# A change to a kernel

A Trainium2 kernel in raw Bass. Each change is traced through the code before it is run; then its result is given, and at the end why.

## The inputs

From the reference program:

~~~python
D_MODEL = 1024
BATCH = 1
SEQ = 512
DEPTH = 1
N_MEM = 256
A_HEADS = 4
A_HEAD_DIM = 64
A_V_DIM = 2 * A_HEAD_DIM
B_GROUPS = ((128, 1), (512, 4), (2048, 16))
B_HEADS_PER_GROUP = 4
B_HEAD_DIM = 128
C_HEADS = 4
C_HEAD_DIM = 128
N_BRANCHES = 3
BRANCH_WIDTH = 512
D_FF = -(-8 * D_MODEL // (3 * 256)) * 256
Q_BLOCK = 128
EPS = 1e-6
ALIBI_MAX_BIAS = 8.0
A_QK_COLS = A_HEADS * 2 * A_HEAD_DIM
A_V_COLS = A_HEADS * A_V_DIM
B_COLS = len(B_GROUPS) * B_HEADS_PER_GROUP * B_HEAD_DIM
C_Q_COLS = C_HEADS * C_HEAD_DIM
IN_SIZES = (A_QK_COLS, A_QK_COLS, A_V_COLS, B_COLS, B_COLS, B_COLS, C_Q_COLS)
D_IN = sum(IN_SIZES)
DEPTH_2 = 2
CHUNK = 64
D_MIX = D_MODEL
D_A = D_MIX // 2
D_B = D_MIX - D_A
HGRN_KDIM = 128
HGRN_HEADS = D_A // HGRN_KDIM
HGRN_VDIM = D_A // HGRN_HEADS
POOL_WINDOWS = (2, 4, 8, 16)
POOL_GROUPS = len(POOL_WINDOWS)
POOL_CH = D_B // POOL_GROUPS
D_IN_2 = 4 * D_A + D_B
D_FF_2 = ((8 * D_MODEL // 3) + 127) // 128 * 128
XA_HEADS = 4
def setup_inputs(seed=0):
    out = dict(first_inputs(seed))
    for name, value in second_inputs(seed + 1).items():
        if name != "x":
            out[name + "_2"] = value
    return out
def setup_inputs(seed=0):
    import zlib
    import numpy as np
    out = dict(_drawn_inputs(seed))
    spreads = {}
    factors = {'b_gate': 8.0,
     'a_q_norm': 4.396,
     'a_k_norm': 4.758,
     'a_lambda_k1': 8.0,
     'a_lambda_q2': 8.0,
     'a_subln': 4.902,
     'b_q_norm': 8.0,
     'b_k_norm': 8.0,
     'mem_norm': 8.0,
     'c_q_norm': 8.0,
     'c_k_norm': 8.0,
     'norm_ffn': 2.847,
     'xa_norm_2': 5.387,
     'mem_norm_2': 3.686,
     'ffn2_norm_2': 4.833}
    for name, (base, spread) in spreads.items():
        noise = np.random.default_rng([zlib.crc32(name.encode()), seed]).standard_normal(out[name].shape)
        drawn = base * np.exp(spread * noise) if base else spread * noise
        out[name] = __import__('jax').numpy.asarray(drawn.astype(out[name].dtype))
    for name, factor in factors.items():
        out[name] = (out[name] * factor).astype(out[name].dtype)
    return out
~~~

## The kernel

This version passes the check below. Parts that the changes do not touch are left out, as marked.

~~~python
import math
from contextlib import ExitStack
import numpy as np
import concourse.bass as bass
from concourse import mybir
P = 128
F32 = mybir.dt.float32
F32R = mybir.dt.float32r
U8 = mybir.dt.uint8
ACT = mybir.ActivationFunctionType
ALU = mybir.AluOpType
AX = mybir.AxisListType
T = 512
NT = T // P
# ... lines 15 to 18 left out
EPS = 1e-6
NHEAD = 4
# ... lines 21 to 24 left out
RING = 4
AHEAD = 2
LAMBDA_INIT = 0.8 - 0.6 * math.exp(0.0)
LAYERS = 2
KB = 1024
def column_plan():
    plan, at = {}, 0
# ... lines 32 to 42 left out
class Schedule:
    def __init__(self):
        self.steps = []
        self.units = []
        self.njobs = 0
        self.next_unit = 0
        self.nsq = 0
        self.sq_reader = {}
# ... lines 51 to 56 stand in the diff
            a["sq_free"] = self.sq_reader.get(a["sq"])
            self.nsq += 1
            self.sq_reader[a["sq"]] = (("hsum", a["id"]) if kind == "hsq" else
                                       ("xs" if kind == "refresh" else "ms", (a["n"], a["m"])))
        if kind in ("refresh", "memfresh") and a["m"] == 0:
            a["ssum_free"] = self.last_sum
        if kind in ("rstd", "rstdm"):
            self.last_sum = ("sum", (kind, a["n"]))
        self.steps.append((kind, a))
    def unit(self, name, l, tiles):
# ... lines 67 to 72 stand in the diff
        norms, self.norms = self.norms, []
        for kind, n in norms:
            self.step(kind, n=n)
        self.step("evac", j=j, tile0=tile0, nk=nk, **a)
        self.flush()
        return j
    def open_units(self, upto):
        while self.next_unit <= upto:
            self.step("unit", u=self.next_unit)
            self.next_unit += 1
    def column(self, name, l, column, /, **a):
        t0 = len(self.units) * UT
        self.unit(name, l, [(k, column) for k in a.get("rows", range(DC))])
        return self.job(t0, DC, **a)
    def flush(self):
# ... lines 88 to 93 stand in the diff
    state = [0, 0]
    def fill():
        state[1] += 1
        upto = len(work) * min(state[1], slots) // slots
        while state[0] < upto:
# ... lines 99 to 101 left out
def build_schedule():
    s = Schedule()
    step, column = s.step, s.column
    step("setup")
    for m in range(DC):
        step("refresh", n=0, m=m, gain="norm_mix")
    s.norms.append(("rstd", 0))
# ... lines 109 to 118 stand in the diff
    for h in range(NHEAD):
        for w, (c, g) in enumerate((("Q", "a_q_norm"), ("K", "a_k_norm"))):
            j = column("w_in", 0, 4 * w + h, rhs="x", n=T, evac="scale", dst=("A" + c, h), need=needx)
# ... lines 122 to 124 left out
            hnorm(("A" + c, h), ("A" + c, h), g, "halves", T, 64, [("evac", j)])
# ... lines 126 to 130 left out
        vturn(id=("A", h), src=("VT", h % 2), nt=NT, dst=("AV", h), need=("evac", j))
    gates = []
    def gate_chunk(n, m, dst, free=()):
        j = column("w_gate", 0, 8 * n + m, rhs="x", n=T, evac="scale", dst=dst, free=list(free))
        gates.append(dict(n=n, m=m, dst=dst, need=("evac", j)))
# ... lines 136 to 140 left out
    def attend(tiles, work, after_pv=None):
        nonlocal ntiles
        kind = tiles[0]["kind"]
        ahead = 1 if kind in "AB" else 2
        before = ntiles - 1
        fill = spread(work, 20 if kind == "X" else 2 * len(tiles))
        due = []
        def pv():
# ... lines 149 to 173 left out
        if kind not in "AB":
# ... lines 175 to 178 left out
    def bias(i):
        if i < 2 * NHEAD * NT:
            kind, rest = ("A", i) if i < NHEAD * NT else ("B", i - NHEAD * NT)
# ... lines 182 to 193 left out
    def b_jobs(h):
        out = []
        for g in range(3):
            for w, (c, gain) in enumerate((("Q", "b_q_norm"), ("K", "b_k_norm"))):
                def go(g=g, w=w, c=c, gain=gain):
                    dst = (f"B{c}{h % 2}", g)
                    free = [("score", b_tiles[h - 2][-1]["i"])] if h >= 2 else []
                    j = column("w_in", 0, 12 + 12 * w + 4 * g + h, rhs="x", n=T, evac="scale", dst=dst, free=free)
                    hnorm((f"B{c}{g}", h), dst, gain, "ones", T, P, [("evac", j)])
                out.append(go)
            def go(g=g):
                nv = 3 * h + g
                free = [("v", ("B", *divmod(nv - 2, 3)))] if nv >= 2 else [("v", ("A", 2 + nv))]
                j = column("w_in", 0, 36 + 4 * g + h, rhs="x", n=T, evac="scale", dst=("VT", nv % 2), free=free)
# ... lines 208 to 214 stand in the diff
               for h in range(NHEAD) for t in range(NT)]
    gates_a = [lambda m=m: gate_chunk(0, m, ("Y", m)) for m in range(DC)]
    first_b = b_jobs(0)
    gates_a[0]()
    attend(a_tiles, gates_a[1:] + first_b[:7],
# ... lines 220 to 229 stand in the diff
            j = column("w_in", 0, 48 + h, rhs="x", n=T, evac="scale", dst=("CQ", h))
            hnorm(("CQ", h), ("CQ", h), "c_q_norm", "ones", T, P, [("evac", j)])
# ... lines 232 to 238 stand in the diff
                + [lambda: s.norms.append(("rstdm", n))])
    for go in memory(0, 0, "mem_norm"):
# ... lines 241 to 244 left out
    needm = {k: [("ml", (0, k))] for k in range(DC)}
    for h in range(NHEAD):
# ... lines 247 to 249 left out
        j = column("w_mem_kv", 0, 4 + h, rhs="mem", n=NM, evac="scalem", dst=("VT", h % 2),
                   free=[("v", ("C", h - 2))] if h >= 2 else [("v", ("B", 3, 2))])
        vturn(id=("C", h), src=("VT", h % 2), nt=NM // P, dst=("CV", h), need=("evac", j))
# ... lines 253 to 280 left out
    for l in range(LAYERS):
# ... lines 282 to 285 left out
        def pair_jobs(pr):
            out = []
            for ws, hhs in (((0, 1), (0, 1)), ((2,), (0, 1)), ((3,), (0, 1))):
                for hh, w in [(hh, w) for hh in hhs for w in ws]:
                    h = 2 * pr + hh
                    c = ("HQ", "HF", None, "HG")[w]
                    def go(h=h, hh=hh, w=w, c=c):
# ... lines 293 to 296 left out
                        else:
                            free = [("v", (l, h - 2))] if h >= 2 else []
# ... lines 299 to 302 left out
        def pool_job(g):
            column("w_in_2", l, 16 + g, rhs="x", n=T, evac="scale", dst=("U", 0))
            step("poolsum", l=l, g=g)
        def pool_rest(g):
            step("pool", l=l, g=g)
            step("split", id=("M", l, 4 + g), src=("U", 1), dst=("MIX", 4 + g), need=[("pooled", (l, g))])
        def levels(pr, plan):
            for li in range(10):
# ... lines 311 to 328 stand in the diff
            first = norm_of(0)
            between()
# ... lines 331 to 333 left out
        step("poolload", l=l, after=("evac", s.njobs - 1))
# ... lines 335 to 361 left out
        def value_job(c):
            nonlocal needm
            free = [("v", vids[-2])] if len(vids) >= 2 else []
            vt = ("VT", len(vids) % 2)
# ... lines 366 to 373 left out
        levels(1, [[first_end, second_pair[7], second_sum] + memparts[:4], memparts[4:] + [memsum],
                   [kv[0], kv[1], second_end], kv[2:4],
                   [lambda: step("hsilu", l=l, pr=1, need=("hn", ("H", l, 1)))] + kv[4:6],
# ... lines 377 to 380 left out
        first_end()
        kv[14]()
# ... lines 383 to 389 stand in the diff
            j = column("w_out_2", l, m, rows=(4, 5, 6, 7, 0, 1, 2, 3), rhs="mix", n=T, evac="resid", m=m, c=1.0, need=need)
            step("refresh", n=norm, m=m, gain=f"xa_norm_2_{l}", need=("evac", j))
        s.norms.append(("rstd", norm))
        needx, jq = {k: [("xl", (norm, k))] for k in range(DC)}, {}
# ... lines 394 to 410 left out
        last = l == LAYERS - 1
# ... lines 412 to 418 left out
class Counts:
    def __init__(self, known=None):
        self.known = known
        self.now = {}
        self.at = {}
    def mark(self, name, key, n=1):
        self.now[name] = self.now.get(name, 0) + n
        self.at[(name, key)] = self.now[name]
    def value(self, name, key):
        if self.known is None:
# ... lines 429 to 438 stand in the diff
DMAS = ["d_cols", "d_consts", "d_masks", "d_mem", "d_reload", "d_poolw", "d_out"]
def program(nc, dram, counts):
    ctx = ExitStack()
    with ctx:
# ... lines 443 to 448 left out
        last = {}
        def sig(name, key=None):
            counts.mark(name, key)
            last[engine_of[name]] = (sems[name], counts.now[name])
            return sems[name], 1
        def on(name, key=None):
            return sems[name], counts.value(name, key)
# ... lines 456 to 468 left out
        X = fixed("x_res", [P, DC, T])
        xh_at = top[0]
        XH = fixed("x_hi", [P, DC, T], F32R)
        XL = fixed("x_lo", [P, DC, T], F32R)
# ... lines 473 to 475 left out
        SQ = fixed("sq", [P, 2, T])
        cols = fixed("cols", [P, NCOL])
        ones = fixed("ones", [P, P])
        halves = fixed("halves", [P, P])
        ident = fixed("ident", [P, P])
        masks = fixed("masks", [P, 7, P], U8)
        poolrec = fixed("poolrec", [P, 4, 16])
        small = fixed("small", [P, 96])
        arena = top[0]
        def area(name, kb, shape, dt=F32):
            size = int(np.prod(shape[1:])) * 4
            assert arena + kb * KB + size <= nc.sbuf_usable_end, (name, kb, size, nc.sbuf_usable_end - arena)
            return nc.alloc_sbuf_tensor_at(name, shape, dt, offset=arena + int(kb * KB))
        masks_f = area("masks_f", 98, [P, 7, P])
        AQ, AK, AV = (area(n, o, [P, NHEAD, T]) for n, o in (("a_q", 0), ("a_k", 8), ("a_v", 16)))
# ... lines 491 to 497 left out
        CQ = area("c_q", 24, [P, NHEAD, T])
        CK = area("c_k", 32, [P, NHEAD, NM])
        CV = area("c_v", 36, [P, NHEAD, NM])
# ... lines 501 to 509 left out
                return MRAW[:, m, :], MH, ML
            return MRAW2[m // 4][:, m % 4, :], MH2, ML2
        SP = area("probs", 70, [P, 2, 1024])
# ... lines 513 to 519 stand in the diff
        FG, FU, FS, FM = (area(n, o, [P, T]) for n, o in (("ffn_g", 88), ("ffn_u", 90), ("ffn_s", 92), ("ffn_m", 94)))
        HQ = [area(f"h_q{s}", o, [P, 2, T]) for s, o in ((0, 0), (1, 42))]
        HF = [area(f"h_f{s}", o, [P, 2, T]) for s, o in ((0, 4), (1, 46))]
# ... lines 523 to 528 left out
        A128 = area("h_a128", 36, [P, 2, 2, P])
        A256 = area("h_a256", 38, [P, 2, 2, 2 * P])
        HVT = area("hvt_sb", 58, [P, 2, T])
# ... lines 532 to 538 stand in the diff
        XK = area("x_k", 0, [P, DC, NM])
        XV = area("x_v", 24, [P, DC, NM])
        XOH, XOL = (area(n, o, [P, DC, T], F32R) for n, o in (("xo_hi", 32), ("xo_lo", 48)))
        YH, YL = (area(n, o, [P, DC, T], F32R) for n, o in (("y_hi", 32), ("y_lo", 48)))
        bufs = {"AQ": AQ, "AK": AK, "AV": AV, "AO": AO, "VT": VT, "GT": GT, "Y": X, "CQ": CQ, "CK": CK, "CV": CV,
                "BQ0": BQ[0], "BQ1": BQ[1], "BK0": BK[0], "BK1": BK[1], "BV0": BV[0], "BV1": BV[1],
                "HQ0": HQ[0], "HQ1": HQ[1], "HF0": HF[0], "HF1": HF[1], "HG0": HG[0], "HG1": HG[1],
                "HV0": HV[0], "HV1": HV[1], "HVT": HVT, "HO0": HO[0], "HO1": HO[1], "GC": GC, "U": UB, "XQ": XQ, "XK": XK, "XV": XV}
        parts = {"x": (XH, XL), "h": (HH, HL), "mem": (MH, ML), "mem2": (MH2, ML2), "OA": (OAH, OAL), "OB": (OBH, OBL),
                 "OC": (OCH, OCL), "mix": (MIXH, MIXL), "xo": (XOH, XOL), "y": (YH, YL)}
        def buf(where):
            return bufs[where[0]][:, where[1], :]
        def col(name, m=0):
            return cols[:, COLS[name][0] + m:COLS[name][0] + m + 1]
        def gain_of(name):
            base, _, m = name.partition(":")
            return col(base, int(m or 0))
        LAM = small[:, 4:5]
        def lb(l, m):
            return small[:, 28 + 8 * l + m:29 + 8 * l + m]
        def one_minus_lb(l, m):
# ... lines 560 to 566 stand in the diff
        TR = flat[:, 2 * T:4 * T]
# ... lines 568 to 573 stand in the diff
        jobs = [a for k, a in SCHEDULE.steps if k == "job"]
        def probs(a):
            return SP[:, a["i"] % 2, :] if a["kind"] in "AB" else SP4[:, a["i"] % SPS, :]
        def score_bank(a):
            return ((0, 1), S) if a["kind"] in "AB" else ((a["i"] % 2,), PS[:, a["i"] % 2, 0:NM])
# ... lines 579 to 583 left out
        def _(sp):
            def load(i, c):
                if not isinstance(i, int):
                    sp.wait_ge(sems["unit_free"], i * RING + (c - RING + 1))
                src = dram["weights"][bass.ds(i * RING + c, 1)].rearrange("a p n -> (a p) n")
                sp.dma_start(raw[c][:, :], src).then_inc(raw_landed[c], 16)
# ... lines 590 to 598 left out
            for u in range(NU // RING * RING, NU):
                sp.wait_ge(sems["unit_free"], u - RING + 1)
                sp.dma_start(raw[u % RING][:, :], dram["weights"][u]).then_inc(raw_landed[u % RING], 16)
            for m in range(DC):
                sp.wait_ge(*on("fin", m))
                sp.dma_start(dram["out"][:, m, :], X[:, m, :]).then_inc(sems["d_out"], 16)
            sp.wait_ge(sems["d_out"], 16 * DC)
# ... lines 606 to 611 stand in the diff
            def three(out, hi, lo, xhi, xlo, start, stop):
                pe.matmul(out, hi, xhi, start=start, stop=False)
                pe.matmul(out, hi, xlo, start=False, stop=False)
                return pe.matmul(out, lo, xhi, start=False, stop=stop)
            def norm_sum(kind, norm):
                mem = kind == "rstdm"
                n = NM if mem else T
                pe.wait_ge(*on("ms" if mem else "xs", (norm, DC - 1)))
                wait_free("O")
                pe.matmul(O[:, 0:n], ones[:, :], SSUM[:, 0:n], start=True, stop=True)\
                    .then_inc(*sig("sum", (kind, norm)))
                free["O"] = ("msd" if mem else "sd", norm)
            for kind, a in SCHEDULE.steps:
                if kind == "setup":
                    pe.wait_ge(sems["d_cols"], 32)
                    pe.wait_ge(*on("setup", "prod"))
                    pe.matmul(O[:, 0:2], ones[0:64, :], small[0:64, 0:2], start=True, stop=True)\
                        .then_inc(*sig("lam_mm"))
# ... lines 630 to 632 left out
                elif kind in ("rstd", "rstdm"):
                    norm_sum(kind, a["n"])
                elif kind == "job":
                    xhi, xlo = parts[a["rhs"]]
                    n = a["n"]
# ... lines 638 to 643 stand in the diff
                        if c == 0 or k == 0:
                            pe.wait_ge(sems["unit_ready"], tile // UT + 1)
                        for key in a.get("need", {}).get(a["rows"][k] if "rows" in a else k, []):
                            pe.wait_ge(*on(*key))
                        if a.get("first"):
# ... lines 649 to 652 left out
                        mm = three(out, hi, lo, xhi[:, kk, 0:n], xlo[:, kk, 0:n], k == 0, k == a["nk"] - 1)
                        if c == UT - 1:
# ... lines 655 to 667 stand in the diff
                    src = buf(a["src"])
                    for t in range(a["nt"]):
                        mm = pe.transpose(TR[:, t * P:(t + 1) * P], src[:, t * P:(t + 1) * P], ident[:, :])
                    mm.then_inc(*sig("vt", a["id"]))
                    free["T0"] = ("v", a["id"])
                elif kind == "score":
# ... lines 674 to 683 left out
                    if what == "A":
                        for c in range(2):
                            r = slice(64 * c, 64 * c + 64)
                            mm = pe.matmul(sc[:, c * T:(c + 1) * T], AQ[r, h, tt], AK[r, h, :], start=True, stop=True)
                    elif what == "B":
                        q, k = BQ[h % 2], BK[h % 2]
                        pe.matmul(sc[:, 0:T], q[:, 0, tt], k[:, 0, :], start=True, stop=True)
                        for g in (1, 2):
                            o = T + (g - 1) * P
                            mm = pe.matmul(sc[:, o:o + P], q[:, g, tt], k[:, g, tt], start=True, stop=True)
                    elif what == "C":
                        mm = pe.matmul(sc, CQ[:, h, tt], CK[:, h, :], start=True, stop=True)
                    else:
                        for c in range(2):
                            mm = pe.matmul(sc, XQ[:, 2 * h + c, tt], XK[:, 2 * h + c, :],
                                           start=(c == 0), stop=(c == 1))
                    mm.then_inc(*sig("score", i))
                    for b in slots:
                        free[f"S{b}"] = ("nmax", i) if what in "AB" else ("exp", i)
                elif kind == "turn":
                    i = a["i"]
                    pe.wait_ge(*on("pn", i))
                    wait_free("T0", "T1") if a["kind"] == "B" else wait_free("T0")
                    for c in range(kinds[a["kind"]]):
                        mm = pe.transpose(TR[:, c * P:(c + 1) * P], probs(a)[:, c * P:(c + 1) * P], ident[:, :])
# ... lines 709 to 712 left out
                elif kind == "pv":
# ... lines 714 to 718 left out
                    if what == "A":
                        for c in range(NT):
                            mm = pe.matmul(O, AV[:, h, c * P:(c + 1) * P], PT[:, c, :], start=(c == 0), stop=(c == NT - 1))
                    elif what == "B":
# ... lines 723 to 729 left out
                        for c in range(1, NT):
                            mm = pe.matmul(O, v[:, 0, c * P:(c + 1) * P], PT[:, c, :], start=False, stop=(c == NT - 1))
                    elif what == "C":
                        for c in range(2):
                            mm = pe.matmul(O, CV[:, h, c * P:(c + 1) * P], PT[:, c, :], start=(c == 0), stop=(c == 1))
                    else:
                        for c in range(2):
                            mm = pe.matmul(O, XV[:, 2 * h, c * P:(c + 1) * P], PT[:, c, :], start=(c == 0), stop=(c == 1))
                        mm.then_inc(*sig("pv", (i, 0)))
                        wait_free("T1")
                        for c in range(2):
                            mm = pe.matmul(TR[:, T:2 * T], XV[:, 2 * h + 1, c * P:(c + 1) * P], PT[:, c, :],
# ... lines 742 to 745 left out
                elif kind == "ffn":
# ... lines 747 to 749 left out
                    def gate_up(i):
                        for jj in range(2):
                            for w, (name, first) in enumerate((("fg", fg0), ("fu", fu0))):
# ... lines 753 to 756 left out
                                for k in range(DC):
# ... lines 758 to 761 left out
                                    mm = three(PS[:, c, :], whi[r][:, cc], wlo[r][:, cc], XH[:, k, :], XL[:, k, :],
                                               k == 0, k == DC - 1)
                                mm.then_inc(sems["unit_free"], 1)
# ... lines 765 to 773 left out
                elif kind == "level":
# ... lines 775 to 779 left out
                    for hh in range(2):
                        o = hh * T
                        if 1 <= li <= 7:
                            size = 1 << (li - 1)
                            for c in range(NT):
                                def second(ap):
                                    return ap.rearrange("p (b two h) -> p b two h", two=2, h=size)[:, :, 1, :]
                                mm = pe.matmul(second(out[:, o + c * P:o + (c + 1) * P]), k[:, hh, c * P:(c + 1) * P],
# ... lines 788 to 795 left out
                        for sc, t0, t1, at in pairs:
                            w = (t1 - t0) * P
                            mm = pe.matmul(out[:, o + at * P:o + at * P + w], k[:, hh, sc * P:(sc + 1) * P],
# ... lines 799 to 802 left out
                elif kind == "hout":
# ... lines 804 to 813 left out
                    for t, group in enumerate(terms):
                        for x, (sc, w) in enumerate(group):
                            mm = pe.matmul(O[:, t * P:(t + 1) * P], v[:, sc * P:(sc + 1) * P], w, start=(x == 0),
# ... lines 817 to 827 left out
        def _(act):
# ... lines 829 to 836 left out
            sd_reader = [None]
            for kind, a in SCHEDULE.steps:
# ... lines 839 to 852 left out
                elif kind == "refresh":
# ... lines 854 to 861 left out
                    act.activation(SQ[:, a["sq"], :], X[:, m, :], ACT.Square).then_inc(*sig("sq", (n, m)))
                    if a["gain"] != "final_norm_2":
                        copy(XH[:, m, :], X[:, m, :], col(a["gain"], m)).then_inc(*sig("xh", (n, m)))
# ... lines 865 to 875 left out
                elif kind == "memfresh":
# ... lines 877 to 880 left out
                    raw_m, hi, _ = mem_tensors(n, m)
                    act.wait_ge(*on(*a["sq_free"]))
                    act.activation(SQ[:, a["sq"], 0:NM], raw_m, ACT.Square).then_inc(*sig("msq", (n, m)))
                    copy(hi[:, m, :], raw_m, col(a["gain"], m)).then_inc(*sig("mh", (n, m)))
                elif kind == "rstd":
                    root(a["n"])
                elif kind == "rstdm":
                    act.wait_ge(*on("sum", (kind, a["n"])))
                    act.activation(RSTDM[:, :], O[:, 0:NM], ACT.Sqrt, bias=EPS, scale=1.0 / D).then_inc(*sig("msd", a["n"]))
                elif kind == "hsq":
                    for key in a["need"]:
# ... lines 892 to 904 stand in the diff
                    for key in a.get("dfree", []):
                        act.wait_ge(*on(*key))
                    copy(buf(a["dst"]), TR[:, 0:a["nt"] * P]).then_inc(*sig("v", a["id"]))
                elif kind == "gate":
                    act.wait_ge(*on(*a["need"]))
                    act.activation(buf(a["dst"]), buf(a["dst"]), ACT.Sigmoid,
                                   bias=col("b_gate", 8 * a["n"] + a["m"])).then_inc(*sig("gate", (a["n"], a["m"])))
                elif kind == "bias":
                    i, w = a["i"], T if a["kind"] == "A" else 768
                    if i >= BIAS_SLOTS:
                        act.wait_ge(*on("nmax", i - BIAS_SLOTS))
                    act.dma_start(BIAS[:, i % BIAS_SLOTS, 0:w], dram["bias" + a["kind"]][a["h"], :, a["t"]])\
                        .then_inc(d_bias[i % BIAS_SLOTS], 16)
                elif kind == "score":
                    i, what = a["i"], a["kind"]
                    act.wait_ge(*on("nmax", i))
# ... lines 921 to 926 left out
                    elif what == "B":
                        p = probs(a)[:, 0:768]
                        act.activation(p, p, ACT.Exp, bias=nmx[:, 0:1], accum_out=tot[:, 0:1]).then_inc(*sig("exp", i))
                    else:
                        act.wait_ge(*on("turned", a.get("before", i - SPS)))
                        act.activation(probs(a)[:, 0:NM], score_bank(a)[1], ACT.Exp, bias=nmx[:, 0:1],
                                       scale=1.0 if what == "C" else 256 ** -0.5,
                                       accum_out=tot[:, 0:1]).then_inc(*sig("exp", i))
                elif kind == "turn":
                    i, t, nk = a["i"], a["t"], kinds[a["kind"]]
                    act.wait_ge(*on("turned", i))
                    if t == 0 and i:
                        act.wait_ge(*on("pv", i - 1))
# ... lines 940 to 963 left out
                elif kind == "ffn":
# ... lines 965 to 978 left out
                    last["act"] = (sems["silu"], counts.now["silu"])
# ... lines 980 to 982 left out
                elif kind == "hprep":
# ... lines 984 to 987 left out
                    act.activation(HK[:, :, :], HF[pr][:, :, :], ACT.Sigmoid, scale=-1.0).then_inc(*sig("sigm", (l, pr, 0)))
# ... lines 989 to 995 left out
        def _(dve):
            def after_own():
                if "dve" in last:
                    dve.wait_ge(*own("dve"))
            def low(u, i=0):
                dve.wait_ge(sems["unit_hi"], i * RING + (u + 1))
                dve.tensor_tensor(wlo[u % RING][:, :], raw[u % RING][:, :], whi[u % RING][:, :].bitcast(F32),
                                  ALU.subtract).then_inc(sems["unit_ready"], 1)
# ... lines 1004 to 1009 stand in the diff
                    la = COLS["lambdas"][0]
                    dve.tensor_tensor(small[0:64, 0:2], cols[0:64, la:la + 4:2], cols[0:64, la + 1:la + 4:2],
                                      ALU.mult).then_inc(*sig("setup", "prod"))
                    for name, c in (("a_q_norm", 64 ** -0.5), ("b_q_norm", P ** -0.5), ("c_q_norm", P ** -0.5),
                                    ("a_subln", 1.0 - LAMBDA_INIT)):
                        dve.tensor_scalar(col(name), col(name), c, None, ALU.mult).then_inc(*sig("setup", name))
                    l0, l1 = (cols[:, COLS[f"lb_logits_2_{l}"][0]:COLS[f"lb_logits_2_{l}"][0] + 4] for l in range(2))
                    mx, e0, e1, tot = small[:, 8:12], small[:, 12:16], small[:, 16:20], small[:, 20:24]
                    dve.tensor_tensor(mx, l0, l1, ALU.max).then_inc(*sig("setup", "lbm"))
                    after_own()
                    dve.tensor_tensor(e0, l0, mx, ALU.subtract).then_inc(*sig("setup", "lbd0"))
                    dve.tensor_tensor(e1, l1, mx, ALU.subtract).then_inc(*sig("setup", "lbd"))
                    dve.wait_ge(*on("lb_exp"))
                    dve.tensor_tensor(tot, e0, e1, ALU.add).then_inc(*sig("setup", "lbs"))
                    after_own()
                    dve.reciprocal(small[:, 24:28], tot).then_inc(*sig("setup", "lbr"))
                    after_own()
                    dve.memset(small[:, 28:32], 0.0).then_inc(*sig("setup", "lb0"))
                    dve.memset(small[:, 32:36], 1.0).then_inc(*sig("setup", "lb0n"))
                    dve.tensor_tensor(small[:, 36:40], e1, small[:, 24:28], ALU.mult).then_inc(*sig("setup", "lb1"))
                    dve.tensor_tensor(small[:, 40:44], e0, small[:, 24:28], ALU.mult).then_inc(*sig("setup", "lb1n"))
                    dve.wait_ge(*on("lam_exp"))
                    dve.scalar_tensor_tensor(LAM, small[:, 2:3], LAMBDA_INIT, small[:, 3:4], ALU.add, ALU.subtract)\
                        .then_inc(*sig("setup", "lam"))
# ... lines 1034 to 1036 left out
                elif kind == "masks":
                    dve.wait_ge(sems["d_consts"], 48)
                    dve.wait_ge(sems["d_masks"], 16)
                    dve.tensor_copy(masks[:, :, :], masks_f[:, :, :]).then_inc(*sig("setup", "masks"))
                elif kind in ("refresh", "memfresh"):
# ... lines 1042 to 1044 left out
                    sq = SQ[:, a["sq"], 0:w]
                    after_own()
                    dve.wait_ge(*on("msq" if mem else "sq", (n, m)))
# ... lines 1048 to 1050 left out
                        dve.tensor_copy(SSUM[:, 0:w], sq).then_inc(*sig("ms" if mem else "xs", (n, m)))
# ... lines 1052 to 1054 left out
                    if a["gain"] != "final_norm_2":
                        src, hi, lo = mem_tensors(n, m) if mem else (X[:, m, :], XH, XL)
                        dve.wait_ge(*on("mh" if mem else "xh", (n, m)))
                        dve.scalar_tensor_tensor(lo[:, m, :], src, col(a["gain"], m),
                                                 hi[:, m, :].bitcast(F32), ALU.mult, ALU.subtract)\
                            .then_inc(*sig("ml" if mem else "xl", (n, m)))
                elif kind == "rstd":
                    rstd(a["n"])
                elif kind == "rstdm":
                    dve.wait_ge(*on("msd", a["n"]))
                    dve.reciprocal(RSTDM[:, :], RSTDM[:, :]).then_inc(*sig("rstdm", a["n"]))
                elif kind == "evac":
# ... lines 1067 to 1072 left out
                    if a["evac"] in ("scale", "scalem"):
                        r = RSTD[:, :] if a["evac"] == "scale" else RSTDM[:, :]
                        dve.tensor_tensor(buf(a["dst"])[:, 0:a["n"]], out, r, ALU.mult).then_inc(*sig("evac", a["j"]))
# ... lines 1076 to 1080 left out
                    elif a["evac"] == "back":
                        dve.tensor_tensor(FG[:, :], out, X[:, m, :], ALU.add).then_inc(*sig("evac", a["j"]))
# ... lines 1083 to 1085 left out
                    else:
# ... lines 1087 to 1089 left out
                        if b == 0:
                            dve.tensor_tensor(y, out, y, ALU.mult).then_inc(*sig("evac", a["j"]))
                        else:
                            g = buf(a["gate"])
                            dve.tensor_tensor(g, out, g, ALU.mult).then_inc(*sig("evac", a["j"]))
                            after_own()
                            dve.tensor_tensor(y, y, g, ALU.add).then_inc(*sig("y", (b, m)))
                            if b == 2:
# ... lines 1098 to 1111 stand in the diff
                    mx, nmx = pair_of(MAX, i), pair_of(NEG_MAX, i)
                    after_own()
                    if what in "AB":
                        dve.wait_ge(d_bias[i % BIAS_SLOTS], 16 * (i // BIAS_SLOTS + 1))
                    if i >= 2 and what in "AB":
                        dve.wait_ge(*on("turned", i - 2))
                    dve.wait_ge(*on("score", i))
# ... lines 1119 to 1125 left out
                    elif what == "B":
                        dve.tensor_tensor_reduce(probs(a)[:, 0:768], S[:, 0:768], BIAS[:, i % BIAS_SLOTS, :],
                                                 1.0, -1e30, ALU.add, ALU.max, mx[:, 0:1]).then_inc(*sig("max", i))
# ... lines 1129 to 1131 left out
                    dve.tensor_scalar(nmx[:, 0:n], mx[:, 0:n], -(256 ** -0.5) if what == "X" else -1.0, None,
                                      ALU.mult).then_inc(*sig("nmax", i))
                elif kind == "probs":
# ... lines 1135 to 1140 left out
                    dve.reciprocal(rs[:, 0:n], tot[:, 0:n]).then_inc(*sig("ptmp", ("r", i)))
                    after_own()
                    p = probs(a)[:, 0:w]
                    if what == "A":
                        q = probs(a)[:, T:2 * T]
                        dve.tensor_scalar(q, q, rs[:, 1:2], LAM, ALU.mult, ALU.mult).then_inc(*sig("ptmp", ("q", i)))
                        after_own()
                        dve.scalar_tensor_tensor(p, p, rs[:, 0:1], q, ALU.mult, ALU.subtract).then_inc(*sig("pn", i))
                    else:
                        dve.tensor_scalar(p, p, rs[:, 0:1], None, ALU.mult).then_inc(*sig("pn", i))
# ... lines 1151 to 1155 left out
                        dve.tensor_copy(AO[:, h, :], O).then_inc(*sig("pvd", ("A", h)))
# ... lines 1157 to 1172 left out
                    dve.tensor_tensor(lo[:, c, :], buf(a["src"]), hi[:, c, :].bitcast(F32), ALU.subtract)\
                        .then_inc(*sig("olo", a["id"]))
                elif kind == "ffn":
# ... lines 1176 to 1182 left out
                    def chunk(i, jj):
                        peeled = isinstance(i, int)
                        f = i * 2 + jj
                        def at(w):
# ... lines 1187 to 1193 left out
                        dve.wait_ge(sems["unit_free"], i * 4 + (u0 + 2 * jj + 1))
                        dve.tensor_tensor(FG[:, :], PS[:, 2 * jj, :], RSTD[:, :], ALU.mult).then_inc(sems["fg"], 1)
                        dve.wait_ge(sems["unit_free"], i * 4 + (u0 + 2 * jj + 2))
# ... lines 1197 to 1226 left out
                elif kind == "level":
# ... lines 1228 to 1242 left out
                    src = S if li % 2 == 0 else TR
# ... lines 1244 to 1280 left out
                    dve.tensor_copy(HO[a["pr"]][:, a["hh"], :], O).then_inc(*sig("ho", (a["l"], h)))
# ... lines 1282 to 1285 left out
                    dve.tensor_tensor(HO[a["pr"]][:, a["hh"], :], HO[a["pr"]][:, a["hh"], :], HG[a["pr"]][:, a["hh"], :], ALU.mult)\
# ... lines 1287 to 1323 left out
def distance_constants():
# ... lines 1325 to 1333 left out
    for h in range(NHEAD):
# ... lines 1335 to 1337 left out
        rest = np.broadcast_to(np.concatenate([g1, g2], 1)[:, None, :], (P, NT, 2 * P))
# ... lines 1339 to 1347 left out
    rec = np.zeros((P, 4, 16), np.float32)
# ... lines 1349 to 1364 left out
    for name, (at, n) in COLS.items():
# ... lines 1366 to 1376 left out
def kernel(**inputs):
# ... lines 1378 to 1385 left out
    for _ in range(2):
        nc = bacc.Bacc("TRN2", target_bir_lowering=False, num_devices=1)
        dram = {k: nc.dram_tensor(f"in_{k}", a.shape, mybir.dt.from_np(a.dtype), kind="ExternalInput").ap()
                for k, a in arrays.items()}
        dram["out"] = nc.dram_tensor("out_x", (P, DC, T), F32, kind="ExternalOutput").ap()
# ... lines 1391 to 1396 left out
~~~

## The check

Each version is built for the chip and then run in the instruction-level simulator with its race detector on. The run must end, and the outputs must be finite and agree with the reference within bounds. A version can fail by a data race, a semaphore race, a deadlock, NaN or inf, wrong values, a read of memory that it has not written, or a refusal by the build. The simulator fills memory that was never written with NaN and refuses most reads of bytes that still belong to an earlier tile.

## Change 1, to the kernel above

~~~diff
--- before.py
+++ after.py
@@ -51,6 +51,9 @@
         self.last_sum = None
         self.norms = []
         self.later = []
+        self.inverses = []
+        self.nsums = 0
+        self.groups = 0
     def step(self, kind, /, **a):
         if kind in ("refresh", "memfresh", "hsq"):
             a["sq"] = self.nsq % SQS
@@ -67,6 +70,7 @@
         self.units.append((name, l, tiles))
     def job(self, tile0, nk, /, **a):
         self.open_units((tile0 + nk - 1) // UT + AHEAD)
+        self.settle()
         j = self.njobs
         self.njobs += 1
         self.step("job", j=j, tile0=tile0, nk=nk, **a)
@@ -88,6 +92,24 @@
         later, self.later = self.later, []
         for go in later:
             go()
+    def drain(self):
+        while self.later:
+            self.flush()
+    def settle(self):
+        inverses, self.inverses = self.inverses, []
+        for id, form in inverses:
+            self.step("hinv", id=id, form=form, last=inverses[-1][0])
+        self.groups += 1
+    def hsums(self, id, ones, n, dim, sq):
+        form = dict(nt=n // P, w=2 if ones == "halves" else 1, dim=dim, slot=self.nsums % 4, k=self.nsums, group=self.groups)
+        self.nsums += 1
+        self.step("hsum", id=id, ones=ones, sq=sq, form=form, bank=(self.njobs + 1) % 3, behind=self.njobs - 2)
+        self.inverses.append((id, form))
+        return form
+    def hscale(self, id, form, /, **a):
+        self.settle()
+        self.step("hturn", id=id, form=form)
+        self.step("hscale", id=id, **a)
     def defer(self, go):
         self.later.append(go)
 def spread(work, slots):
@@ -109,10 +131,10 @@
     def hnorm(id, src, gain, ones, n, dim, need):
         step("hsq", id=id, src=src, n=n, need=need)
         sq = s.steps[-1][1]["sq"]
-        def rest():
-            step("hnorm", id=id, ones=ones, n=n, dim=dim, sq=sq)
-            step("hscale", id=id, src=src, gain=gain, n=n)
-        s.defer(rest)
+        def sums():
+            form = s.hsums(id, ones, n, dim, sq)
+            s.defer(lambda: s.hscale(id, form, src=src, gain=gain, n=n))
+        s.defer(sums)
     def vturn(**a):
         s.defer(lambda: step("vturn", **a))
     needx = {k: [("xl", (0, k))] for k in range(DC)}
@@ -208,7 +230,7 @@
                 vturn(id=("B", h, g), src=("VT", nv % 2), nt=NT, dst=(f"BV{h % 2}", g), need=("evac", j),
                       dfree=[("pv", b_tiles[h - 2][-1]["i"])] if h >= 2 else [])
             out.append(go)
-        return out
+        return [out[k] for k in (0, 1, 2, 3, 4, 6, 7, 5, 8)]
     b_tiles = [[dict(kind="B", h=h, t=t, need=[("hn", (f"B{c}{g}", h)) for c in "QK" for g in range(3)],
                      need_v=[("v", ("B", h, g)) for g in range(3)]) for t in range(NT)] for h in range(NHEAD)]
     a_tiles = [dict(kind="A", h=h, t=t, need=[("hn", ("AQ", h)), ("hn", ("AK", h))], need_v=[("v", ("A", h))])
@@ -220,10 +242,11 @@
            lambda h: hnorm(("AO", h), ("AO", h), "a_subln", "ones", T, P, [("pvd", ("A", h))]))
     first_b[7]()
     for h in range(NHEAD):
+        if h == NHEAD - 1:
+            first_b[8]()
         step("split", id=("A", h), src=("AO", h), dst=("OA", h), need=[("hn", ("AO", h))])
-    first_b[8]()
     branch(0, "OA", lambda m: ("Y", m), True)
-    s.flush()
+    s.drain()
     c_queries = []
     for h in range(NHEAD):
         def go(h=h):
@@ -232,7 +255,7 @@
         c_queries.append(go)
     for h in range(NHEAD):
         attend(b_tiles[h], b_jobs(h + 1) if h + 1 < NHEAD else c_queries)
-        s.flush()
+        s.drain()
     def memory(n, which, gain):
         return ([lambda: step("memload", n=n, which=which, after=("evac", s.njobs - 1))]
                 + [lambda m=m: step("memfresh", n=n, m=m, gain=gain, after=("evac", s.njobs - 1)) for m in range(DC)]
@@ -311,18 +334,19 @@
                 step("level", l=l, pr=pr, li=li)
                 for go in plan[li]:
                     go()
-            s.flush()
+            s.drain()
         def hprep(pr, j):
             step("hprep", l=l, pr=pr, need=("evac", j))
         def heads_out(pr, between):
+            forms = []
             def norm_of(hh):
                 h = 2 * pr + hh
                 step("hsq", id=("H", l, h), src=(f"HO{pr}", hh), n=T, need=[("ho", (l, h))])
                 sq = s.steps[-1][1]["sq"]
-                return lambda: step("hnorm", id=("H", l, h), ones="ones", n=T, dim=P, sq=sq)
+                return lambda: forms.append(s.hsums(("H", l, h), "ones", T, P, sq))
             def end(hh):
                 h = 2 * pr + hh
-                step("hscale", id=("H", l, h), src=(f"HO{pr}", hh), gain=f"hgrn_norm_2_{l}:{h}", n=T)
+                s.hscale(("H", l, h), forms[hh], src=(f"HO{pr}", hh), gain=f"hgrn_norm_2_{l}:{h}", n=T)
                 step("hgate", l=l, pr=pr, hh=hh)
                 step("split", id=("M", l, h), src=(f"HO{pr}", hh), dst=("MIX", h), need=[("hgated", (l, h))])
             step("hout", l=l, pr=pr, hh=0)
@@ -383,7 +407,7 @@
         second_sum()
         second_end()
         kv[15]()
-        s.flush()
+        s.drain()
         norm += 1
         for m in range(DC):
             need = {k: [("olo", ("M", l, k))] for k in range(DC)} if m == 0 else {}
@@ -429,10 +453,10 @@
             return 1
         return self.known[(name, key)]
 RAISES = {
-    "pe": ["unit_free", "job_mid", "sum", "hsum", "score", "turned", "vt", "pv", "lev", "ho_mm", "pool_mm", "lam_mm"],
+    "pe": ["unit_free", "job_mid", "sum", "hsum", "hrt", "score", "turned", "vt", "pv", "lev", "ho_mm", "pool_mm", "lam_mm"],
     "act": ["sq", "xh", "sd", "msq", "mh", "msd", "hsq", "hsd", "exp", "pt", "v", "ohi", "gate", "yhi", "silu",
             "sigm", "lam_exp", "lb_exp", "hgs", "unit_hi"],
-    "dve": ["setup", "xs", "xl", "rstd", "ms", "ml", "rstdm", "evac", "x", "hrec", "hn", "max", "nmax", "pn", "pvd",
+    "dve": ["setup", "xs", "xl", "rstd", "ms", "ml", "rstdm", "evac", "x", "hms", "hinv", "hn", "max", "nmax", "pn", "pvd",
             "olo", "y", "ylo", "fg", "fu", "fm", "fhh", "fhl", "fin", "hprep", "qkt", "lvd", "ho", "hgated",
             "pooled", "ptmp", "unit_ready"],
 }
@@ -513,7 +537,6 @@
         SP4 = SP[:, :, :].rearrange("p a n -> p (a n)").rearrange("p (a n) -> p a n", a=SPS)
         PT = area("probs_t", 78, [P, 6, T])
         SD = area("sd", 90, [P, T])
-        REC = area("rec", 92, [P, T])
         VT = area("vt_sb", 94, [P, 2, T])
         GT = area("gate_sb", 98, [P, 2, T])
         HH, HL = (area(n, o, [P, NF, T], F32R) for n, o in (("h_hi", 0), ("h_lo", 44)))
@@ -532,7 +555,6 @@
         MIXH, MIXL = (area(n, o, [P, DC, T], F32R) for n, o in (("mix_hi", 62), ("mix_lo", 78)))
         UB = area("pool_u", 94, [P, 3, T])
         HSD = area("h_sd", 100, [P, T])
-        HREC = [area(f"h_rec{s}", o, [P, T]) for s, o in ((0, 4), (1, 46))]
         HO = [area(f"h_o{s}", o, [P, 2, T]) for s, o in ((0, 0), (1, 42))]
         PW = area("pool_w_sb", 68, [P, 4, P])
         XQ = area("x_q", 8, [P, DC, T])
@@ -560,7 +582,7 @@
             return small[:, 32 + 8 * l + m:33 + 8 * l + m]
         def pair_of(first, i):
             return small[:, first + 2 * (i % SPS):first + 2 * (i % SPS) + 2]
-        MAX, NEG_MAX, TOTAL, RECIP = 48, 56, 64, 72
+        MAX, NEG_MAX, TOTAL, RECIP, INVERSE = 48, 56, 64, 72, 80
         PS = ctx.enter_context(nc.psum_tensor("ps", [P, 8, T], F32))
         flat = PS[:, :, :].rearrange("p b n -> p (b n)")
         S = flat[:, 0:2 * T]
@@ -568,6 +590,11 @@
         O = PS[:, 7, :]
         def bank(j):
             return PS[:, 4 + j % 3, :]
+        def sums_at(bank, form):
+            return PS[:, 4 + bank, 8 * form["slot"]:8 * form["slot"] + form["nt"] * form["w"]]
+        def inverse_of(form):
+            at = INVERSE + 8 * (form["k"] % 2)
+            return small[:, at:at + form["nt"] * form["w"]]
         def job_done(a):
             end = a["tile0"] + a["nk"]
             return on("unit_free", end // UT - 1) if end % UT == 0 else on("job_mid", a["j"])
@@ -606,6 +633,7 @@
         @block.tensor
         def _(pe):
             free = {}
+            sums_in = {}
             def wait_free(*slots):
                 for step in {free[slot]: 1 for slot in slots if slot in free}:
                     pe.wait_ge(*on(*step))
@@ -638,6 +666,8 @@
                     out = bank(a["j"])[:, 0:n]
                     if a["j"] >= 3:
                         pe.wait_ge(*on("evac", a["j"] - 3))
+                    for id, _ in sums_in.pop(a["j"] % 3, []):
+                        pe.wait_ge(*on("hms", id))
                     for k in range(a["nk"]):
                         tile = a["tile0"] + k
                         c = tile % UT
@@ -655,13 +685,29 @@
                             mm.then_inc(*sig("unit_free", tile // UT))
                         elif k == a["nk"] - 1:
                             mm.then_inc(*sig("job_mid", a["j"]))
-                elif kind == "hnorm":
+                elif kind == "hsum":
+                    form, w = a["form"], a["form"]["w"]
                     pe.wait_ge(*on("hsq", a["id"]))
+                    if a["behind"] >= 0:
+                        pe.wait_ge(*on("evac", a["behind"]))
+                    for id, group in sums_in.get(a["bank"], []):
+                        if group != form["group"]:
+                            pe.wait_ge(*on("hms", id))
+                    out = sums_at(a["bank"], form)
+                    picks = halves[:, 0:P:P // 2] if a["ones"] == "halves" else ones[:, 0:1]
+                    for c in range(form["nt"]):
+                        mm = pe.matmul(out[:, c * w:(c + 1) * w], SQ[:, a["sq"], c * P:(c + 1) * P], picks,
+                                       start=True, stop=True)
+                    mm.then_inc(*sig("hsum", a["id"]))
+                    sums_in.setdefault(a["bank"], []).append((a["id"], form["group"]))
+                elif kind == "hturn":
+                    pe.wait_ge(*on("hsd", a["id"]))
                     wait_free("O")
-                    lhs = halves if a["ones"] == "halves" else ones
-                    pe.matmul(O[:, 0:a["n"]], lhs[:, :], SQ[:, a["sq"], 0:a["n"]], start=True, stop=True)\
-                        .then_inc(*sig("hsum", a["id"]))
-                    free["O"] = ("hsd", a["id"])
+                    sd = HSD if a["id"][0] == "H" else SD
+                    for c in range(a["form"]["nt"]):
+                        mm = pe.transpose(O[:, c * P:(c + 1) * P], sd[:, c * P:(c + 1) * P], ident[:, :])
+                    mm.then_inc(*sig("hrt", a["id"]))
+                    free["O"] = ("hn", a["id"])
                 elif kind == "vturn":
                     pe.wait_ge(*on(*a["need"]))
                     wait_free("T0")
@@ -892,13 +938,16 @@
                         act.wait_ge(*on(*key))
                     act.wait_ge(*on(*a["sq_free"]))
                     act.activation(SQ[:, a["sq"], 0:a["n"]], buf(a["src"]), ACT.Square).then_inc(*sig("hsq", a["id"]))
-                elif kind == "hnorm":
-                    act.wait_ge(*on("hsum", a["id"]))
+                elif kind == "hinv":
+                    form = a["form"]
+                    cells = form["nt"] * form["w"]
+                    act.wait_ge(*on("hinv", a["id"]))
                     if sd_reader[0] is not None:
-                        act.wait_ge(*on("hrec", sd_reader[0]))
-                    sd = HSD if a["id"][0] == "H" else SD
-                    act.activation(sd[:, 0:a["n"]], O[:, 0:a["n"]], ACT.Sqrt, bias=EPS,
-                                   scale=1.0 / a["dim"]).then_inc(*sig("hsd", a["id"]))
+                        act.wait_ge(*on("hrt", sd_reader[0]))
+                    sd = (HSD if a["id"][0] == "H" else SD)[:, 0:form["nt"] * P]
+                    act.activation(sd.rearrange("p (a b) -> p a b", a=cells),
+                                   inverse_of(form).rearrange("p (a b) -> p a b", b=1)
+                                   .broadcast_to([P, cells, P // form["w"]]), ACT.Sqrt).then_inc(*sig("hsd", a["id"]))
                     sd_reader[0] = a["id"]
                 elif kind == "vturn":
                     act.wait_ge(*on("vt", a["id"]))
@@ -1004,6 +1053,7 @@
             def rstd(n):
                 dve.wait_ge(*on("sd", n))
                 dve.reciprocal(RSTD[:, :], RSTD[:, :]).then_inc(*sig("rstd", n))
+            sum_bank, inverted = {}, {}
             for kind, a in SCHEDULE.steps:
                 if kind == "setup":
                     dve.wait_ge(sems["d_cols"], 32)
@@ -1098,14 +1148,24 @@
                                 dve.wait_ge(*on("yhi", m))
                                 dve.tensor_tensor(YL[:, m, :], y, YH[:, m, :].bitcast(F32), ALU.subtract)\
                                     .then_inc(*sig("ylo", m))
+                elif kind == "hsum":
+                    sum_bank[a["id"]] = a["bank"]
+                elif kind == "hinv":
+                    form = a["form"]
+                    inv = inverse_of(form)
+                    if form["k"] >= 2:
+                        dve.wait_ge(*on("hsd", inverted[form["k"] - 2]))
+                    inverted[form["k"]] = a["id"]
+                    dve.wait_ge(*on("hsum", a["last"]))
+                    dve.tensor_scalar(inv, sums_at(sum_bank[a["id"]], form), 1.0 / form["dim"], EPS, ALU.mult, ALU.add)\
+                        .then_inc(*sig("hms", a["id"]))
+                    after_own()
+                    dve.reciprocal(inv, inv).then_inc(*sig("hinv", a["id"]))
                 elif kind == "hscale":
                     n = a["n"]
-                    sd, rec = (HSD, HREC[a["id"][2] // 2]) if a["id"][0] == "H" else (SD, REC)
-                    after_own()
-                    dve.wait_ge(*on("hsd", a["id"]))
-                    dve.reciprocal(rec[:, 0:n], sd[:, 0:n]).then_inc(*sig("hrec", a["id"]))
-                    after_own()
-                    dve.scalar_tensor_tensor(buf(a["src"]), buf(a["src"]), gain_of(a["gain"]), rec[:, 0:n],
+                    after_own()
+                    dve.wait_ge(*on("hrt", a["id"]))
+                    dve.scalar_tensor_tensor(buf(a["src"]), buf(a["src"]), gain_of(a["gain"]), O[:, 0:n],
                                              ALU.mult, ALU.mult).then_inc(*sig("hn", a["id"]))
                 elif kind == "score":
                     i, t, what = a["i"], a["t"], a["kind"]
~~~

### Trace

1. The diff, hunk by hunk.
- `Schedule.__init__`: adds `inverses`, `nsums`, `groups`.
- `job`: adds `settle()` after `open_units`, before the job number is taken.
- New `drain`, `settle`, `hsums`, `hscale`: sums go to job bank `(njobs + 1) % 3`, 8-column slot `nsums % 4`.
- `hnorm`: two deferrals instead of one.
- `b_jobs`: order 0,1,2,3,4,6,7,5,8; touches `VT` slots.
- After the A attention: `first_b[8]()` moves before split 3; several `flush` become `drain`.
- `heads_out`: collects `forms`; `end` calls `s.hscale`.
- `RAISES`: PE gains `hrt`; DVE gains `hms`, `hinv`, loses `hrec`.
- `REC`, `HREC` removed; `INVERSE` = 80 in `small`; `sums_at`, `inverse_of` added.
- PE: `sums_in`, waits on `hms` in jobs, steps `hsum` and `hturn` (bank 7).
- ACT: `hinv` writes `SD`/`HSD` by Sqrt of a broadcast.
- DVE: `hinv` writes `small`; `hscale` reads `O`.

2. Arithmetic. `pe.matmul(out[:, c*w:(c+1)*w], SQ[:, sq, c*P:(c+1)*P], picks)` gives, per token of chunk c, the sum over features. For "ones" w=1, 4 cells. For "halves" `halves[:, 0:128:64]` takes columns 0 and 64, so cells are 2c and 2c+1. DVE forms 1/(sum/dim + EPS); ACT's Sqrt writes `sd` as cells × 128/w: chunk c, half s lands in columns 128c+64s..+63. The transpose puts it on partitions 64s..64s+63, columns 128c..+127, the layout the old reciprocal had. With n=256, nt=2 and `O[:, 0:256]` is fully written. The values close, given `halves` as the block matrix the old sum needed; its construction is left out.

3. Operand rules. Moving sizes are 1 and 2, and the fp32 result stays in one bank. Each matmul has `start=True, stop=True`; per the Trainium skill's PSUM page this clears only written bits, not data, so the second chunk leaves the first intact. No accumulation is open in that bank, since a job's matmuls are all issued within its own step. The `hscale` instruction has one PSUM tensor input (`O`) and one from SBUF, within the same page's limit of one. DVE's `hinv` reads PSUM and writes SBUF. `sd` is [P, 8, 64] or [P, 4, 128], or with n=256 [P, 2, 128], matching the broadcast. The `broadcast_to` method itself is not shown elsewhere in the printed lines.

4. Could the sums overwrite a job result not yet read? At njobs=N the bank is (N+1)%3, last used by job N-2. PE waits `on("evac", N-2)`. For N=2: bank 0, job 0, wait on evac 0. For N=5: bank 0, job 3. The next job there is N+1, and it executes `for id, _ in sums_in.pop(a["j"] % 3, [])` with a wait on `hms`. Job N lies in another bank. Closed at both ends.

5. Could PE write a second sum while DVE reads the first in the same bank, a collision even at disjoint columns? In one group, DVE waits `on("hsum", a["last"])`, the last sum of the group, before any read. Across groups PE waits `hms` of every entry whose group differs. `groups` rises on each `settle`, and every job settles, so one group has one N and one bank. Columns reach 8*3+8=32. Closed.

6. `small` cells: INVERSE runs 80..95, inside 96. `RECIP` is 72 and the spacing of 8 gives four pairs, ending at 79. Reuse at k%2: DVE waits `hsd` of k-2, which ACT raises after reading those cells. Between `tensor_scalar` and `reciprocal` stands `after_own()`. ACT waits `hinv`. Any use of cells 80..95 in left-out lines cannot be seen.

7. `SD`/`HSD`: ACT writes after `hrt` of the previous id, PE reads after `hsd`, so transposes never see the next id's values. DVE `hscale` waits `hrt`, so later DVE writers of the `SD` range (`FU`, at 90) follow PE's read. Removing `REC`/`HREC` frees bytes and no reader of them remains in the diff.

8. Bank 7: `hturn` does `wait_free("O")` and leaves `free["O"] = ("hn", id)`. The next user, such as `norm_sum`, waits for it, and `hn` is raised by the instruction that reads `O`. Old code left `hsd` there, so the same mechanism carries the new, later release. Closed.

9. Deadlock: most waits refer to earlier steps. The exception is a group of two: ACT's `hinv` Y waits `hrt` X, whose `hturn` comes later. Example in A: a projection norm X and an `AO` norm Y deferred together. Flush gives hsum X, hsum Y; the next job N opens its units, then settles, so the ACT and DVE unit work needed by job N already precedes the blocked `hinv` Y. PE runs job N, DVE its evac, then flush issues `hturn` X first. It needs `hsd` X (done) and `O` free. Would a pending `rstd` between job and flush put `("sd", norm)` into `O` behind the blocked ACT? `norms` holds `("rstd", 0)` before any head norm, and `rstdm` in the first block is queued after `s.drain()`. In the second block the plan puts `second_sum` and `memsum` before `kv[0]`; only one inverse is pending, and `first_end` has already issued its `hturn`. ACT passes. No cycle there.

10. With three in a group DVE's third `hinv` waits `hsd` of the first, which is not blocked. `SQ` has slots reused after `hsum`; the sums still run at the next flush as before, so the number of pending squares does not grow.

11. Double deferral. Last A head: `AO` 3 squares at its pv; `first_b[7]` flushes the sum; `first_b[8]`, now before split 3, settles and flushes `hscale`; split 3 then waits a raised `hn`. For `AO` 2: at slot 26 of 32, 11 of 14 works are issued, so several flushes remain, and `first_b[7]` adds one. B heads: K2 is item 6, V1 sums it, V2 scales it, `drain` clears the rest before the next attention. CQ 3: `drain` loops sum then scale. CK 3: the V job flushes its sum, leaving [hscale, vturn], which one flush clears; the flush itself is in left-out lines.

12. V order: still V0, V1, V2, so nv and `VT` alternate. V2 (nv=2) waits `v` of V0; V1 (nv=1) waits `("v", ("A", 3))`; next head's V0 (nv=3) waits `v` of V1, whose vturn ran in V2's flush. Closed.

13. `forms[hh]`: hh=0's sum is appended before `second_sum`, and `first_end` precedes it in the plan; at the end `first_end()` stands before `second_sum()`. Where the first sum is called is left out. Semaphore counts: each name has one raising engine, and `hsum` is counted in PE order, so waiting for the last covers all.

14. Weighing: no fault was found. The riskiest new access is the sum written into a borrowed job bank, closed by `pe.wait_ge(*on("evac", a["behind"]))` before and the `hms` waits after; next is the forward wait on `hrt`, closed by `open_units` preceding `settle`. Residual risk lies in unseen flush places, pool banks and the broadcast form. The forecast is a pass.

Verdict before the run: it passes the check (chance of passing: 77 in 100).

### Result

The version passed the check. It also gave the right result on a Trainium2 chip.

## Why change 1 passed

A near version failed with a data race:

~~~text
PsumBankConflict: PSUM bank conflict (core 0): DVE READ(ps) and the earlier PE WRITE(ps) both use PSUM bank 6, partitions 0-31, and nothing orders them: the earlier instruction is PE instruction #942 and engine DVE is only synchronized with PE instructions through #938.
Prior Instruction I-1394 :  PE Matmult out=[dt.float32@ps_set+3083:[[4096, 128], [1, 1]]] in=[dt.float32@ones_69_set:[[128, 128], [1, 1]], dt.float32@sq_67_set+896:[[1024, 128], [1, 128]]] start_tensor_calc=True stop_tensor_calc=True tile_size=(128, 128) tile_position=(0, 0)  update:S[hsum]++1
[cut]
~~~

From that version to this one:

~~~diff
--- before.py
+++ after.py
@@ -54,4 +54,5 @@
         self.inverses = []
         self.nsums = 0
+        self.groups = 0
     def step(self, kind, /, **a):
         if kind in ("refresh", "memfresh", "hsq"):
@@ -98,7 +99,8 @@
         inverses, self.inverses = self.inverses, []
         for id, form in inverses:
-            self.step("hinv", id=id, form=form)
+            self.step("hinv", id=id, form=form, last=inverses[-1][0])
+        self.groups += 1
     def hsums(self, id, ones, n, dim, sq):
-        form = dict(nt=n // P, w=2 if ones == "halves" else 1, dim=dim, slot=self.nsums % 4, k=self.nsums)
+        form = dict(nt=n // P, w=2 if ones == "halves" else 1, dim=dim, slot=self.nsums % 4, k=self.nsums, group=self.groups)
         self.nsums += 1
         self.step("hsum", id=id, ones=ones, sq=sq, form=form, bank=(self.njobs + 1) % 3, behind=self.njobs - 2)
@@ -665,5 +667,5 @@
                     if a["j"] >= 3:
                         pe.wait_ge(*on("evac", a["j"] - 3))
-                    for id in sums_in.pop(a["j"] % 3, []):
+                    for id, _ in sums_in.pop(a["j"] % 3, []):
                         pe.wait_ge(*on("hms", id))
                     for k in range(a["nk"]):
@@ -689,4 +691,7 @@
                     if a["behind"] >= 0:
                         pe.wait_ge(*on("evac", a["behind"]))
+                    for id, group in sums_in.get(a["bank"], []):
+                        if group != form["group"]:
+                            pe.wait_ge(*on("hms", id))
                     out = sums_at(a["bank"], form)
                     picks = halves[:, 0:P:P // 2] if a["ones"] == "halves" else ones[:, 0:1]
@@ -695,5 +700,5 @@
                                        start=True, stop=True)
                     mm.then_inc(*sig("hsum", a["id"]))
-                    sums_in.setdefault(a["bank"], []).append(a["id"])
+                    sums_in.setdefault(a["bank"], []).append((a["id"], form["group"]))
                 elif kind == "hturn":
                     pe.wait_ge(*on("hsd", a["id"]))
@@ -1152,5 +1157,5 @@
                         dve.wait_ge(*on("hsd", inverted[form["k"] - 2]))
                     inverted[form["k"]] = a["id"]
-                    dve.wait_ge(*on("hsum", a["id"]))
+                    dve.wait_ge(*on("hsum", a["last"]))
                     dve.tensor_scalar(inv, sums_at(sum_bank[a["id"]], form), 1.0 / form["dim"], EPS, ALU.mult, ALU.add)\
                         .then_inc(*sig("hms", a["id"]))
~~~

The sums of several head norms share one borrowed job bank, 8 columns apart. DVE may therefore read one sum while PE still writes the next. Disjoint columns do not help: the PSUM page of the Trainium skill says two engines on one bank and quadrant at once collide.

The near version let DVE wait only for `on("hsum", a["id"])`. Its message shows that. The PE write at `ps` 3083 is bank 6 (3072) plus 11: slot 1, chunk 3. It reads `sq` at 896, which is square slot 1, chunk 3. DVE was synchronized through #938 and the write is #942. DVE's read is not printed in full; likely it is the `tensor_scalar` on the preceding sum of the same group.

Here `dve.wait_ge(*on("hsum", a["last"]))` holds every read of a group until its last sum is written. PE raises `hsum` in program order and its matmuls complete in order, so that count covers all of them. In the other direction, `if group != form["group"]` with `pe.wait_ge(*on("hms", id))` keeps a new group's sums off a bank until DVE has read the old ones. Every `job` calls `settle`, so one group has one `njobs` and one bank. Jobs entering the bank wait for `hms` through `sums_in.pop`.

The trace in hindsight. The forecast was right. Step 5 decided it: it asked about a same-bank collision at disjoint columns and closed both directions with the lines that the near version lacks or has weaker. Step 4 closed the borrowed bank against jobs, and step 13 why one count covers the group. Steps 2 (`halves`), 3 (`broadcast_to`), 6 (other users of cells 80 to 95), 11 (flush places) and 13 (the first sum) rested on left-out lines; the pass and the right chip result settle these for this build. The build and run also settle step 9's deadlock question.

To carry over. When one engine packs small results of several instructions into one PSUM bank and quadrant and another engine reads them, check that the reader waits for the last write of the batch and that the next batch's first write waits for the last read; between two engines on one bank and quadrant disjoint columns protect nothing.
